# A change to a kernel

A Trainium2 kernel in Tile for eight cores. Each change is traced through the code before it is run; then its result is given, and at the end why.

## The inputs

From the reference program:

~~~python
D_MODEL = 1024
BATCH = 1
SEQ = 1024
DEPTH = 2
CHUNK = 64
Q_BLOCK = 128
D_MIX = D_MODEL
HEAD_DIM = 64
D_FOX = D_MIX // 2
FOX_HEADS = D_FOX // HEAD_DIM
D_S5 = D_MIX // 4
S5_GROUP_CH = 16
S5_GROUPS = D_S5 // S5_GROUP_CH
S5_STATE = 64
D_RET = D_MIX // 4
RET_HEADS = D_RET // HEAD_DIM
ROPE_BASE = 10000.0
EPS = 1e-6
SPLIT_SIZES = (D_FOX, D_FOX, D_FOX, FOX_HEADS, D_S5, D_RET, D_RET, D_RET, D_MIX)
D_IN_PROJ = 3 * D_FOX + FOX_HEADS + D_S5 + 3 * D_RET + D_MIX
kernel_name = 'hybrid_fox_s5_retention_block'
_drawn_inputs = setup_float32
def setup_float32(seed: int = 0) -> dict:
    key = jax.random.key(0)
    ks = jax.random.split(key, 17)
    f32 = jnp.float32
    x = jax.random.normal(ks[0], (BATCH, SEQ, D_MODEL), f32)
    norm_w = 1.0 + 0.02 * jax.random.normal(ks[1], (DEPTH, D_MODEL), f32)
    w_in = jax.random.normal(ks[2], (DEPTH, D_MODEL, D_IN_PROJ), f32) * D_MODEL ** -0.5
    fox_b_f = 3.0 + 0.5 * jax.random.normal(ks[3], (DEPTH, FOX_HEADS), f32)
    s5_a_re = -0.5 + 0.01 * jax.random.normal(ks[4], (DEPTH, S5_GROUPS, S5_STATE), f32)
    s5_a_im = (math.pi * jnp.arange(S5_STATE, dtype=f32)[None, None, :]
               + 0.01 * jax.random.normal(ks[5], (DEPTH, S5_GROUPS, S5_STATE), f32))
    s5_b_re = jax.random.normal(ks[6], (DEPTH, S5_GROUPS, S5_STATE, S5_GROUP_CH), f32) * (2 * S5_GROUP_CH) ** -0.5
    s5_b_im = jax.random.normal(ks[7], (DEPTH, S5_GROUPS, S5_STATE, S5_GROUP_CH), f32) * (2 * S5_GROUP_CH) ** -0.5
    s5_c_re = jax.random.normal(ks[8], (DEPTH, S5_GROUPS, S5_GROUP_CH, S5_STATE), f32) * S5_STATE ** -0.5
    s5_c_im = jax.random.normal(ks[9], (DEPTH, S5_GROUPS, S5_GROUP_CH, S5_STATE), f32) * S5_STATE ** -0.5
    s5_d = jax.random.normal(ks[10], (DEPTH, D_S5), f32)
    s5_log_dt = jax.random.uniform(ks[11], (DEPTH, S5_GROUPS), f32, math.log(1e-3), math.log(1e-1))
    s5_w_glu = jax.random.normal(ks[12], (DEPTH, D_S5, D_S5), f32) * D_S5 ** -0.5
    ret_gn_w = 1.0 + 0.02 * jax.random.normal(ks[13], (DEPTH, D_RET), f32)
    w_out = jax.random.normal(ks[14], (DEPTH, D_MIX, D_MODEL), f32) * (0.5 * D_MIX ** -0.5)
    final_norm_w = 1.0 + 0.02 * jax.random.normal(ks[15], (D_MODEL,), f32)
    return {'x': x, 'norm_w': norm_w, 'w_in': w_in, 'fox_b_f': fox_b_f,
            's5_a_re': s5_a_re, 's5_a_im': s5_a_im, 's5_b_re': s5_b_re, 's5_b_im': s5_b_im,
            's5_c_re': s5_c_re, 's5_c_im': s5_c_im, 's5_d': s5_d, 's5_log_dt': s5_log_dt,
            's5_w_glu': s5_w_glu, 'ret_gn_w': ret_gn_w, 'w_out': w_out, 'final_norm_w': final_norm_w}
def setup_float32(seed=0):
    import zlib
    import numpy as np
    out = dict(_drawn_inputs(seed))
    spreads = {}
    factors = {'norm_w': 5.652,
     's5_a_re': 64.0,
     's5_a_im': 64.0,
     's5_b_re': 64.0,
     's5_b_im': 64.0,
     's5_c_re': 64.0,
     's5_c_im': 64.0,
     's5_log_dt': 64.0,
     'ret_gn_w': 8.0,
     'final_norm_w': 8.195}
    for name, (base, spread) in spreads.items():
        noise = np.random.default_rng([zlib.crc32(name.encode()), seed]).standard_normal(out[name].shape)
        drawn = base * np.exp(spread * noise) if base else spread * noise
        out[name] = __import__('jax').numpy.asarray(drawn.astype(out[name].dtype))
    for name, factor in factors.items():
        out[name] = (out[name] * factor).astype(out[name].dtype)
    return out
def setup_inputs():
    return {k: jnp.asarray(v).astype(jnp.bfloat16) for k, v in setup_float32(0).items()}
~~~

## The kernel

This version passes the check below. Parts that the changes do not touch are left out, as marked.

~~~python
import math
import ml_dtypes
import numpy as np
import concourse.bass as bass
from concourse import mybir
AF = mybir.ActivationFunctionType
OP = mybir.AluOpType
AX = mybir.AxisListType.X
BF = mybir.dt.bfloat16
HF = mybir.dt.float16
F32 = mybir.dt.float32
ALL = ("core_a", "core_b", "hbm")
# ... lines 13 to 15 left out
def input_shard_spec():
    return {
# ... lines 18 to 23 left out
        "s5_d": (None, ALL),
        "s5_log_dt": (None, ALL),
    }
def _consts():
    bf, hf = ml_dtypes.bfloat16, np.float16
    c = {}
    eye = np.eye(128, dtype=np.float32)
# ... lines 31 to 37 stand in the diff
        d = m % 64
        perm[(m - d) + (d + 32) % 64, m] = 1.0
    isel = np.zeros((128, 8, 16), np.float32)
    for t in range(128):
        isel[t, t % 8, t // 8] = 1.0
    c["packh"] = np.concatenate([perm, isel.reshape(128, 128)], 1).astype(hf)
# ... lines 44 to 63 left out
def kernel(tc, ins, outs):
# ... lines 65 to 72 left out
    dma = nc.sync.dma_start
    dma2 = nc.scalar.dma_start
    cd = {k: nc.inline_tensor(val, name="cst_" + k) for k, val in _consts().items()}
    def after(inst, dep):
        tc.add_manual_dep(inst.ins, dep.ins.name,
                          mybir.DependencyInfo(mybir.DependencyClass.Sync, mybir.DependencyReason.DATA),
                          reason="keep the DMA queue free")
    with tc.sbuf_pool(name="sb", bufs=1) as sb, tc.sbuf_pool(name="wk", bufs=1) as wk, \
            tc.sbuf_pool(name="w2", bufs=2) as w2, \
            tc.psum_pool(name="psb", bufs=2) as psb, tc.psum_pool(name="pss", bufs=4) as pss:
        def big(name):
            return psb.tile([128, 1024], F32, name=name, tag="big")
        def sm(name, shape=(128, 512), dt=F32):
            return pss.tile(list(shape), dt, name=name, tag="sm")
        def T(name, shape, dt, tag=None):
            return wk.tile(list(shape), dt, name=name, tag=tag or name)
        xo = sb.tile([128, 1024], BF, name="xo")
        dma(out=xo[:], in_=x_in[0, bass.ds(pid * 128, 128), :])
        slow = dict(allow_slow_non_contiguous=True)
        identh = sb.tile([128, 128], HF, name="identh")
        are = sb.tile([128, 2], BF, name="are")
        aim = sb.tile([128, 2], BF, name="aim")
        ldt = sb.tile([128, 2], BF, name="ldt")
        nw = sb.tile([128, 2, 8], BF, name="nw")
        dma2(out=identh[:], in_=cd["identh"][:])
        dma2(out=are[:], in_=ins["s5_a_re"].rearrange("l g p -> (g p) l"), **slow)
        dma2(out=aim[:], in_=ins["s5_a_im"].rearrange("l g p -> (g p) l"), **slow)
        for gi in range(2):
# ... lines 101 to 113 stand in the diff
        W = []
        wg = sb.tile([128, 8, 1024], BF, name="wg")
        for l in range(2):
            W.append(dict(
                wa=sb.tile([128, 8, 416], BF, name=f"wa{l}"),
                wg=wg,
                wo=sb.tile([128, 8, 1024], BF, name=f"wo{l}"),
                glu=sb.tile([32, 8, 256], BF, name=f"glu{l}"),
                gn=sb.tile([128, 256], BF, name=f"gn{l}"),
# ... lines 123 to 128 stand in the diff
            segs = [(256, 2312 + hpid * 64 + own * 32, 32), (288, 2312 + hpid * 64 + 32 - own * 32, 32),
                    (320, 1544 + pid * 32, 32), (352, 1024 + pid * 64, 64),
                    (0, pid * 64, 64), (64, 512 + pid * 64, 64),
                    (128, 1800 + hpid * 64, 64), (192, 2056 + hpid * 64, 64)]
            return [eng(out=wa[:, :, dst:dst + n], in_=src[:, :, bass.ds(col, n)], allow_slow_non_contiguous=True)
                    for dst, col, n in segs]
        def load_wg(l):
            src = w_in[l, :, 2568:3592].rearrange("(k p) c -> p k c", p=128)
            return [dma(out=W[l]["wg"][:, 2 * i:2 * i + 2], in_=src[:, 2 * i:2 * i + 2]) for i in range(4)]
        def load_wo(l):
            src = ins["w_out"][l].rearrange("(k p) c -> p k c", p=128)
            r = [dma(out=W[l]["glu"][:], in_=ins["s5_w_glu"][l].rearrange("(r p) c -> p r c", p=32)),
                 dma(out=W[l]["gn"][:], in_=ins["ret_gn_w"][l:l + 1, :].partition_broadcast(128))]
            return r + [dma(out=W[l]["wo"][:, 2 * i:2 * i + 2], in_=src[:, 2 * i:2 * i + 2]) for i in (2, 3, 0, 1)]
# ... lines 143 to 162 stand in the diff
        dma(out=retf[:], in_=cd["retf"][bass.ds(hpid, 1)].rearrange("o p f -> (o p) f"))
        for s in range(4):
# ... lines 165 to 170 stand in the diff
        g.memset(halfpi[:], math.pi / 2)
        ones = sb.tile([128, 128], F32, name="ones")
        v.memset(ones[:], 1.0)
        qa = sb.tile([128, 1024], HF, name="qa")
        ka = sb.tile([128, 1024], HF, name="ka")
        v.memset(qa[64:128], 0.0)
        v.memset(ka[64:128], 0.0)
        v.memset(ka[96:97], -1.0)
        nat = sb.tile([128, 8, 161], HF, name="nat")
# ... lines 180 to 188 left out
        def tl(name, n=2, dt=F32):
            return sb.tile([128, n], dt, name=name)
        def cmul(e, or_, oi, ar, ai, br, bi, shape):
            n = int(np.prod(shape))
            tg = "v" if e is v else "g"
            def tmp(nm):
                t = T(nm + tg, [128, 256], F32)[:, 0:n]
                return t.rearrange("p (a b) -> p a b", b=shape[1]) if len(shape) == 2 else t
            t, t2, t3, t4 = (tmp(nm) for nm in ("cmt", "cmu", "cmv", "cmw"))
            e.tensor_tensor(t, ar, br, OP.mult)
            e.tensor_tensor(t2, ai, bi, OP.mult)
            e.tensor_tensor(t3, ar, bi, OP.mult)
            e.tensor_tensor(t4, ai, br, OP.mult)
            e.tensor_tensor(or_, t, t2, OP.subtract)
# ... lines 203 to 209 stand in the diff
            v.tensor_tensor(th[:], aim[:], dtt[:], OP.mult)
            v.tensor_tensor(ad[:], are[:], dtt[:], OP.mult)
            mag, mag8 = tl("mag"), tl("mag8")
            a.activation(mag[:], ad[:], AF.Exp)
            a.activation(mag8[:], ad[:], AF.Exp, scale=8.0)
            kk, rr = tl("kk"), tl("rr")
# ... lines 216 to 227 left out
            cs, sn = tl("cs"), tl("sn")
            a.activation(sn[:], rr[:], AF.Sin)
            a.activation(cs[:], ra[:], AF.Sin, scale=-1.0, bias=halfpi[:])
            pr = sb.tile([128, 2, 9], F32, name="pr")
            pi = sb.tile([128, 2, 9], F32, name="pi")
# ... lines 233 to 236 left out
            for n in (1, 2, 4):
                bc = [128, 2, n]
                cmul(v, pr[:, :, n + 1:2 * n + 1], pi[:, :, n + 1:2 * n + 1], pr[:, :, 1:n + 1], pi[:, :, 1:n + 1],
                     pr[:, :, n:n + 1].broadcast_to(bc), pi[:, :, n:n + 1].broadcast_to(bc), (2, n))
            den, lm, fr, fi, tt = tl("den"), tl("lm"), tl("fr"), tl("fi"), tl("tt")
# ... lines 242 to 246 left out
            v.tensor_tensor(fr[:], lm[:], are[:], OP.mult)
            v.tensor_tensor(tt[:], pi[:, :, 1], aim[:], OP.mult)
            v.tensor_tensor(fr[:], fr[:], tt[:], OP.add)
            v.tensor_tensor(fr[:], fr[:], den[:], OP.mult)
            v.tensor_tensor(fi[:], pi[:, :, 1], are[:], OP.mult)
            v.tensor_tensor(tt[:], lm[:], aim[:], OP.mult)
            v.tensor_tensor(fi[:], fi[:], tt[:], OP.subtract)
# ... lines 254 to 280 stand in the diff
            b3 = lambda t: t[:, l:l + 1].broadcast_to([128, 32])
            cmul(e, bb[:, 0], bb[:, 1], braw[:, l, 0], braw[:, l, 1], b3(sp_["fr"]), b3(sp_["fi"]), (32,))
            lb = sb.tile([128, 2, 15, 32], BF, name=f"lb{l}")
            e.memset(lb[:, :, 8:15, :], 0.0)
            f8 = [128, 8, 32]
            cmul(e, lb[:, 0, 0:8], lb[:, 1, 0:8], bb[:, 0].unsqueeze(1).broadcast_to(f8), bb[:, 1].unsqueeze(1).broadcast_to(f8),
                 pr[:, l, 7::-1].unsqueeze(2).broadcast_to(f8), pi[:, l, 7::-1].unsqueeze(2).broadcast_to(f8), (8, 32))
            ctp = sm("ctp", (128, 2, 32), BF)
            for ri in range(2):
                pe.transpose(ctp[:, ri], craw[:, l, ri], identb[0:32, 0:32])
            ctb = sb.tile([128, 2, 32], BF, name=f"ctb{l}")
            a.activation(ctb[:, 0], ctp[:, 0], AF.Copy)
            a.activation(ctb[:, 1], ctp[:, 1], AF.Copy, scale=-1.0)
            mo = sb.tile([128, 2, 8, 32], BF, name=f"mo{l}")
            cr_, cn_ = ctb[:, 0].unsqueeze(1).broadcast_to(f8), ctb[:, 1].unsqueeze(1).broadcast_to(f8)
            lr_, li_ = pr[:, l, 1:9].unsqueeze(2).broadcast_to(f8), pi[:, l, 1:9].unsqueeze(2).broadcast_to(f8)
# ... lines 297 to 308 stand in the diff
            lp = sm("lp", (128, 4, 128), BF)
            for st in range(2):
                for ri in range(2):
                    pe.transpose(lp[:, st * 2 + ri], lb[:, ri, 4 * st:4 * st + 4, :].rearrange("p s c -> p (s c)"), identb)
            a.activation(lbt[:].rearrange("p a b c -> p (a b) c"), lp[:], AF.Copy)
            toep = sb.tile([128, 2, 8, 32], BF, name=f"toep{l}")
            for st in range(2):
                tp = sm("tp", (128, 8, 32))
                t0 = 4 * st
                for t_ in range(t0, 8):
                    for ri in range(2):
                        j0 = 7 - t_ + 4 * st
                        pe.matmul(tp[:, t_], lhsT=lb[:, ri, j0:j0 + 4, :].rearrange("p s c -> p (s c)"),
                                  rhs=ctb[:, ri], start=(ri == 0), stop=(ri == 1))
                a.activation(toep[:, st, t0:8], tp[:, t0:8], AF.Copy)
            S5[l].update(lbt=lbt, toep=toep)
        xres = sb.tile([128, 1024], F32, name="xres")
        hall = [sb.tile([128, 8, 8, 128], HF, name=f"hall{l}") for l in range(2)]
        yf = [sb.tile([128, 8, 64], HF, name=f"yf{l}") for l in range(2)]
        yr = [sb.tile([128, 8, 32], HF, name=f"yr{l}") for l in range(2)]
# ... lines 329 to 331 left out
        with tc.collective(replica_groups=G, shared_outs=[t[:] for t in hall + yf + yr + y5 + lfr], sems=11) as cc:
# ... lines 333 to 336 left out
            def rstd2(ss, nm):
                t = T(nm + "t", [128, 1], F32)
                g.tensor_scalar(t[:], ss[:, 0:1], ss[:, 1:2], 1024.0 * EPS, OP.add, OP.add)
                r = T(nm + "r", [128, 1], F32)
                g.tensor_tensor(r[:], t[:], neghalf[:, 0:1], OP.pow)
                return r
            def norm_ag(l, x, ss):
# ... lines 344 to 350 stand in the diff
                for hh in range(2):
                    for k in range(4 * hh, 4 * hh + 4):
                        pe.transpose(hp[:, k], xn[:, 128 * k:128 * k + 128], identh[:])
                    last = v.tensor_tensor(hto[:, 4 * hh:4 * hh + 4], hp[:, 4 * hh:4 * hh + 4],
                                           nw[:, l, 4 * hh:4 * hh + 4].unsqueeze(2).broadcast_to([128, 4, 128]), OP.mult)
                n = cc.remote_dma_broadcast_einops(hall[l][:].rearrange("p r k t -> p r (k t)"),
                                                   hto[:].rearrange("p k t -> p (k t)"),
                                                   remote_sem=sems[4 * l], repeat="R p f -> S p R f")
                cc.wait_inc(sems[4 * l], n, acquire=[hall[l][:]])
                return hto, last
            def gates(l, hto):
# ... lines 362 to 369 left out
                sg = T("sg", [128, 1024], HF)
                v.scalar_tensor_tensor(sg[:], gt[:], 1.0, gp[:], OP.add, OP.mult)
                g.tensor_tensor(sg[:, 768:1024], sg[:, 768:1024], w["gn"][:], OP.mult)
                return sg
            def proj_nat(l, h, r2s):
                w = W[l]
                for r2 in r2s:
                    np_ = sm("np", (128, 2, 256))
                    for r in range(2):
# ... lines 379 to 395 stand in the diff
                    pe.matmul(fp[:], lhsT=hto[:, k], rhs=wf[:, l, k], start=(k == 0), stop=(k == 7))
                fl, mz, az, lo = (T(n_, [128, 8], F32) for n_ in ("fl", "mz", "az", "lo"))
                v.tensor_tensor(fl[:], fp[:], bfl[:, l], OP.add)
                v.scalar_tensor_tensor(az[:], fl[:], -1.0, fl[:], OP.mult, OP.min)
# ... lines 400 to 409 stand in the diff
                v.memset(ex[:, 0:1], 0.0)
                v.tensor_tensor_scan(ex[:, 1:8], ones[:, 0:7], lf[:, 0:7], 0.0, OP.mult, OP.add)
                cp = sm("cp", (128, 8))
                pe.matmul(cp[:], lhsT=tri[:], rhs=lf, start=True, stop=False)
                pe.matmul(cp[:], lhsT=ones[:], rhs=ex[:], start=False, stop=True)
                cf = T("cf", [128, 8], F32)
                v.tensor_scalar(cf[:], cp[:], 1.0 / 64, None, OP.mult)
                for i in range(3):
                    v.tensor_copy(cqk[:, :, i], cf[:])
# ... lines 419 to 439 stand in the diff
                        pe.matmul(zp[:, pl], lhsT=s5["lbt"][:, st, ri], rhs=U[:, st], start=(st == 0), stop=(st == 1))
# ... lines 441 to 456 stand in the diff
                        pe.matmul(yp[:, tt_], lhsT=s5["toep"][:, st, 4 * tt_:4 * tt_ + 4].rearrange("p t c -> p (t c)"),
                                  rhs=U[:, st], start=(st == 0), stop=False)
                    pe.matmul(yp[:, tt_], lhsT=s5["ddg"][:], rhs=U[:, tt_], start=False, stop=False)
                    for ri in range(2):
                        pe.matmul(yp[:, tt_], lhsT=s5["mo"][:, ri, 4 * tt_:4 * tt_ + 4].rearrange("p t c -> p (t c)"),
                                  rhs=X[:, ri], start=False, stop=(ri == 1))
# ... lines 463 to 470 stand in the diff
                    v.scalar_tensor_tensor(sv[:, :, q, :], y2[32 * q:32 * q + 32], 1.0, yp[32 * q:32 * q + 32],
                                           OP.add, OP.mult)
                n = cc.remote_dma_broadcast_einops(y5[l][:], s5s[:], remote_sem=sems[4 * l + 1],
# ... lines 474 to 527 stand in the diff
                v.tensor_scalar(mu[:], mu[:], 1.0 / 64, None, OP.mult)
                oc = T("oc", [128, 8, 64], F32)
# ... lines 530 to 540 stand in the diff
            mxa = T("mxa", [128, 8], HF)
            PAIRS = [(i, j) for i in range(8) for j in range(i + 1)]
# ... lines 543 to 549 stand in the diff
                pe.matmul(sn_[:, nk - 128:nk], lhsT=identb, rhs=maskn, start=False, stop=True)
                v.reduce_max(mxa[:, i:i + 1], sn_[:, 0:nk], axis=AX)
            def fox_max(hh):
                mxp = sm("mxp", (128, 4, 128), HF)
                for i in range(4):
                    pe.transpose(mxp[96:97, i], mxa[:, 4 * hh + i:4 * hh + i + 1], identh[:])
                v.tensor_copy(qa[96:97, 512 * hh:512 * hh + 512], mxp[96:97].rearrange("p a b -> p (a b)"))
            def fox_sT(c):
                sT = sm("sT", (128, 4, 128))
                for b_, (i, j) in enumerate(PAIRS[4 * c:4 * c + 4]):
                    pe.matmul(sT[:, b_], lhsT=ka[0:97, 128 * j:128 * j + 128], rhs=qa[0:97, 128 * i:128 * i + 128],
                              start=True, stop=(j < i))
                    if j == i:
                        pe.matmul(sT[:, b_], lhsT=identb, rhs=maskt, start=False, stop=True)
                P = w2.tile([128, 4, 128], BF, name="P", tag="P", bufs=4)
                a.activation(P[:], sT[:], AF.Exp, scale=64.0)
                return P
            def fox_pv(c, P, pvs):
                for b_, (i, j) in enumerate(PAIRS[4 * c:4 * c + 4]):
                    if i % 4 == 0 and j == 0:
                        pvs.append(sm("pv", (128, 4, 65)))
                    pe.matmul(pvs[-1][:, i % 4], lhsT=P[:, b_], rhs=nat[:, j, 96:161], start=(j == 0), stop=(j == i))
            def fox_norm(hh, pv, fs):
                rc = w2.tile([128, 4], F32, name="rc", tag="rc")
                v.reciprocal(rc[:], pv[:, :, 64])
                v.tensor_tensor(fs[:, 4 * hh:4 * hh + 4], pv[:, :, 0:64], rc[:].unsqueeze(2).broadcast_to([128, 4, 64]),
                                OP.mult)
            def glu(l, sg, yg):
                zg = sm("zg", (128, 256))
                for r in range(8):
                    pe.matmul(zg[:], lhsT=y5[l][:, r], rhs=W[l]["glu"][:, r], start=(r == 0), stop=(r == 7))
                tg = T("tg", [128, 256], HF)
                a.activation(tg[:], zg[:], AF.Tanh, scale=0.25)
                yn5 = sm("yn5", (128, 8, 32), BF)
                for r in range(8):
                    pe.transpose(yn5[:, r], y5[l][:, r], identb[0:32, 0:32])
                t5 = T("t5", [128, 256], BF)
                v.scalar_tensor_tensor(t5[:], tg[:], 1.0, yn5[:].rearrange("p r c -> p (r c)"), OP.add, OP.mult)
                v.tensor_tensor(yg[:, 512:768], t5[:], sg[:, 512:768], OP.mult)
            def outproj_part(l, yg, yT, po, ks, first, last):
# ... lines 590 to 599 left out
                if first:
                    for k in ks:
                        for nn in range(2):
                            pe.matmul(po[:, 512 * nn:512 * nn + 512], lhsT=yT[:, k], rhs=W[l]["wo"][:, k, 512 * nn:512 * nn + 512],
                                      start=(k == ks[0]), stop=False)
                else:
                    for nn in range(2):
# ... lines 607 to 676 stand in the diff
                for nn in range(2):
# ... lines 678 to 683 stand in the diff
            v.scalar_tensor_tensor(of[:], xres[:], rs[:], fw32[:], OP.mult, OP.mult)
# ... lines 685 to 687 stand in the diff
~~~

## The check

Each version is built for the chip and then run in the instruction-level simulator with its race detector on. The run must end, and the outputs must be finite and agree with the reference within bounds. A version can fail by a data race, a semaphore race, a deadlock, NaN or inf, wrong values, a read of memory that it has not written, or a refusal by the build. The simulator fills memory that was never written with NaN and refuses most reads of bytes that still belong to an earlier tile. Tile gives a tile its slot at its first write; tiles of one tag take their slots in the order in which the code first writes them, while other ready work may be reordered; a deadlock over slots is found when the kernel is built. The race detector takes semaphore waits and drains, with what follows from them, as order. Queue order serves between TensorE's matmuls and transposes, except in the row-tile case below; on another engine it does not order a compute instruction's write after an earlier compute instruction's read, whatever the distance. It also counts as data races, when nothing orders them, two engines on one PSUM bank and 32-partition quadrant, reads included; two matmuls from different row tiles of one tiling mode into one bank and quadrant; and two Pool instructions in which different Q7 cores both read or both write the same 16 partitions, the cores being counted from each operand's start partition. A wait on an engine's compute instruction covers its earlier compute instructions. Most reads of SBUF or PSUM bytes last written under another tensor's name are refused, padding included.

## Change 1, to the kernel above

~~~diff
--- before.py
+++ after.py
@@ -31,7 +31,10 @@
     i = np.arange(128)
     c["identh"] = eye.astype(hf)
     maskn = np.where(i[None, :] > i[:, None], -1e30, 0.0)
-    c["packb"] = np.concatenate([eye, maskn, maskn.T], 1).astype(bf)
+    grp = np.zeros((128, 4))
+    grp[0:64, 0] = grp[64:128, 1] = 1.0
+    grp[0:16, 2] = grp[16:32, 3] = 1.0
+    c["packb"] = np.concatenate([eye, maskn, maskn.T, grp], 1).astype(bf)
     c["tri"] = (i[:, None] <= i[None, :]).astype(np.float32)
     perm = np.zeros((128, 128), np.float32)
     for m in range(128):
@@ -101,13 +104,14 @@
             dma2(out=ldt[64 * gi:64 * gi + 64, :],
                  in_=ins["s5_log_dt"][:, gi:gi + 1].rearrange("l g -> g l").partition_broadcast(64), **slow)
         dma2(out=nw[:], in_=ins["norm_w"].rearrange("l (k p) -> p l k", p=128), **slow)
-        packb = sb.tile([128, 384], BF, name="packb")
+        packb = sb.tile([128, 388], BF, name="packb")
         packh = sb.tile([128, 256], HF, name="packh")
         tri = sb.tile([128, 128], F32, name="tri")
         rope = sb.tile([128, 2, 1024], HF, name="rope")
         retc = sb.tile([128, 256], HF, name="retc")
         retf = sb.tile([128, 2], F32, name="retf")
         identb, maskn, maskt = packb[:, 0:128], packb[:, 128:256], packb[:, 256:384]
+        gmask = sb.tile([128, 4], F32, name="gmask")
         perm, isel = packh[:, 0:128], packh[:, 128:256]
         cost, sint = rope[:, 0], rope[:, 1]
         dect, wqt = retc[:, 0:128], retc[:, 128:256]
@@ -123,6 +127,8 @@
             ))
         bfl = sb.tile([128, 2, 8], BF, name="bfl")
         wf = sb.tile([128, 2, 8, 8], BF, name="wf")
+        bcmp = sb.tile([128, 2, 2, 16], BF, name="bcmp")
+        ccmp = sb.tile([32, 2, 2, 64], BF, name="ccmp")
         def load_wa(l, eng=dma):
             wa = W[l]["wa"]
             src = w_in[l].rearrange("(k p) c -> p k c", p=128)
@@ -143,20 +149,15 @@
         dma(out=bfl[:], in_=ins["fox_b_f"][:, :].partition_broadcast(128), **slow)
         for l in range(2):
             dma(out=wf[:, l], in_=w_in[l, :, 1536:1544].rearrange("(k p) c -> p k c", p=128), **slow)
+        dma2(out=packb[:], in_=cd["packb"][:])
+        for ri, nm in enumerate(("re", "im")):
+            dma(out=bcmp[:, :, ri], in_=ins["s5_b_" + nm].rearrange("l g p h -> (g p) l h"), **slow)
+            dma(out=ccmp[:, :, ri], in_=ins["s5_c_" + nm].rearrange("l g h p -> (g h) l p"), **slow)
         load_wa(0)
         dma(out=tri[:], in_=cd["tri"][:])
-        dma(out=packb[:], in_=cd["packb"][:])
         braw = sb.tile([128, 2, 2, 32], BF, name="braw")
         craw = sb.tile([32, 2, 2, 128], BF, name="craw")
         draw = sb.tile([128, 2], BF, name="draw")
-        v.memset(braw[:], 0.0)
-        v.memset(craw[:], 0.0)
-        for gi in range(2):
-            for ri, nm in enumerate(("re", "im")):
-                dma(out=braw[64 * gi:64 * gi + 64, :, ri, 16 * gi:16 * gi + 16],
-                    in_=ins["s5_b_" + nm][:, gi].rearrange("l p h -> p l h"), **slow)
-                dma(out=craw[16 * gi:16 * gi + 16, :, ri, 64 * gi:64 * gi + 64],
-                    in_=ins["s5_c_" + nm][:, gi].rearrange("l h p -> h l p"), **slow)
         dma(out=packh[:], in_=cd["packh"][:])
         dma(out=rope[:], in_=cd["rope"].rearrange("p (a t) -> p a t", a=2))
         dma(out=retc[:], in_=cd["retc"][bass.ds(hpid, 1)].rearrange("o p f -> (o p) f"))
@@ -165,6 +166,7 @@
             dma(out=draw[32 * s:32 * s + 32, :], in_=ins["s5_d"].rearrange("l c -> c l"), **slow)
         fw = sb.tile([128, 1024], BF, name="fw")
         fw32 = sb.tile([128, 1024], BF, name="fw32")
+        gsc = sb.tile([64, 64, 7], F32, name="gsc")
         neghalf = sb.tile([128, 8], F32, name="neghalf")
         g.memset(neghalf[:], -0.5)
         halfpi = sb.tile([128, 1], F32, name="halfpi")
@@ -203,7 +205,35 @@
             e.tensor_tensor(oi, t3, t4, OP.add)
         S5 = [None, None]
         sp_ = {}
+        def s5_tables():
+            er, ei, cs, sn = (sp_[k] for k in ("er", "ei", "cs", "sn"))
+            qr, qi = [cs], [sn]
+            for n in range(3):
+                r2, i2 = tl(f"qr{n}"), tl(f"qi{n}")
+                cmul(v, r2[:], i2[:], qr[-1][:], qi[-1][:], qr[-1][:], qi[-1][:], (2,))
+                qr.append(r2)
+                qi.append(i2)
+            v.memset(er[:, :, 0:1], 1.0)
+            v.memset(ei[:, :, 0:1], 0.0)
+            v.tensor_copy(er[:, :, 1], qr[-1][:])
+            v.tensor_copy(ei[:, :, 1], qi[-1][:])
+            wr_, wi_ = qr[-1], qi[-1]
+            n = 2
+            while n < 128:
+                r2, i2 = tl(f"wr{n}"), tl(f"wi{n}")
+                cmul(v, r2[:], i2[:], wr_[:], wi_[:], wr_[:], wi_[:], (2,))
+                wr_, wi_ = r2, i2
+                bc = [128, 2, n]
+                cmul(v, er[:, :, n:2 * n], ei[:, :, n:2 * n], er[:, :, 0:n], ei[:, :, 0:n],
+                     wr_[:].unsqueeze(2).broadcast_to(bc), wi_[:].unsqueeze(2).broadcast_to(bc), (2, n))
+                n *= 2
+            v.tensor_copy(sp_["s2a"][:, :, 0], ei[:])
+            v.tensor_scalar(sp_["s2a"][:, :, 1], ei[:], -1.0, None, OP.mult)
         def s5_common():
+            v.tensor_copy(gmask[:], packb[:, 384:388])
+            for gi in range(2):
+                v.tensor_scalar(braw[:, :, :, 16 * gi:16 * gi + 16], bcmp[:], gmask[:, gi:gi + 1], None, OP.mult)
+                v.tensor_scalar(craw[:, :, :, 64 * gi:64 * gi + 64], ccmp[:], gmask[0:32, 2 + gi:3 + gi], None, OP.mult)
             dtt = tl("dtt")
             a.activation(dtt[:], ldt[:], AF.Exp)
             th, ad = tl("th"), tl("ad")
@@ -254,27 +284,8 @@
             v.tensor_tensor(fi[:], fi[:], den[:], OP.mult)
             er = sb.tile([128, 2, 128], F32, name="er")
             ei = sb.tile([128, 2, 128], F32, name="ei")
-            qr, qi = [cs], [sn]
-            for n in range(3):
-                r2, i2 = tl(f"qr{n}"), tl(f"qi{n}")
-                cmul(g, r2[:], i2[:], qr[-1][:], qi[-1][:], qr[-1][:], qi[-1][:], (2,))
-                qr.append(r2)
-                qi.append(i2)
-            g.memset(er[:, :, 0:1], 1.0)
-            g.memset(ei[:, :, 0:1], 0.0)
-            g.tensor_copy(er[:, :, 1], qr[-1][:])
-            g.tensor_copy(ei[:, :, 1], qi[-1][:])
-            wr_, wi_ = qr[-1], qi[-1]
-            n = 2
-            while n < 128:
-                r2, i2 = tl(f"wr{n}"), tl(f"wi{n}")
-                cmul(g, r2[:], i2[:], wr_[:], wi_[:], wr_[:], wi_[:], (2,))
-                wr_, wi_ = r2, i2
-                bc = [128, 2, n]
-                cmul(g, er[:, :, n:2 * n], ei[:, :, n:2 * n], er[:, :, 0:n], ei[:, :, 0:n],
-                     wr_[:].unsqueeze(2).broadcast_to(bc), wi_[:].unsqueeze(2).broadcast_to(bc), (2, n))
-                n *= 2
-            sp_.update(pr=pr, pi=pi, fr=fr, fi=fi, er=er, ei=ei, mag8=mag8)
+            s2a = sb.tile([128, 2, 2, 128], F32, name="s2a")
+            sp_.update(s2a=s2a, pr=pr, pi=pi, fr=fr, fi=fi, er=er, ei=ei, mag8=mag8, cs=cs, sn=sn)
         def s5_prep(l, e):
             pr, pi, er, ei, mag8 = (sp_[k] for k in ("pr", "pi", "er", "ei", "mag8"))
             bb = sb.tile([128, 2, 32], F32, name=f"bb{l}")
@@ -297,12 +308,9 @@
             cmul(e, mo[:, 1], mo[:, 0], cn_, cr_, lr_, li_, (8, 32))
             ddg = sb.tile([128, 128], BF, name=f"ddg{l}")
             g.tensor_tensor(ddg[:], identh[:], draw[:, l:l + 1].broadcast_to([128, 128]), OP.mult)
-            s2 = sb.tile([128, 2, 128], F32, name=f"s2_{l}")
-            g.tensor_copy(s2[:, 0], ei[:, l])
-            g.tensor_scalar(s2[:, 1], ei[:, l], -1.0, None, OP.mult)
             mg = sb.tile([128, 128], F32, name=f"mg{l}")
             g.tensor_copy(mg[:], mag8[:, l:l + 1].broadcast_to([128, 128]))
-            S5[l] = dict(lb=lb, ctb=ctb, ddg=ddg, mo=mo, er=er[:, l], ei=ei[:, l], s2=s2, mg=mg)
+            S5[l] = dict(lb=lb, ctb=ctb, ddg=ddg, mo=mo, er=er[:, l], mg=mg)
         def s5_prep_pe(l):
             lb, ctb = S5[l]["lb"], S5[l]["ctb"]
             lbt = sb.tile([128, 2, 2, 128], BF, name=f"lbT{l}")
@@ -344,7 +352,7 @@
                 rs = rstd2(ss, "rsn")
                 xn = T("xn", [128, 1024], HF, "xnn")
                 hp = sm("hp", (128, 8, 128), HF)
-                hto = w2.tile([128, 8, 128], HF, name="hto", tag="hto")
+                hto = w2.tile([128, 8, 128], HF, name="hto", tag="hto", bufs=1)
                 for hh in range(2):
                     c = slice(512 * hh, 512 * hh + 512)
                     v.tensor_scalar(xn[:, c], x[:, c], rs[:], 32.0, OP.mult, OP.mult)
@@ -379,17 +387,15 @@
                         for k in range(8):
                             pe.matmul(np_[:, r, 0:160], lhsT=h[:, 2 * r2 + r, k], rhs=w["wa"][:, k, 256:416],
                                       start=(k == 0), stop=(k == 7))
-                    if r2 % 2 == 0:
-                        a.activation(nat[:, 2 * r2:2 * r2 + 2, 0:160], np_[:, :, 0:160], AF.Copy)
-                    else:
-                        v.tensor_copy(nat[:, 2 * r2:2 * r2 + 2, 0:160], np_[:, :, 0:160])
-            def proj_chan(l, h, c0, nm):
-                p_ = big(nm)
-                for nn in range(2):
-                    for k in range(8):
-                        pe.matmul(p_[:, 512 * nn:512 * nn + 512], lhsT=W[l]["wa"][:, k, c0:c0 + 128],
-                                  rhs=h[:, 4 * nn:4 * nn + 4, k, :], start=(k == 0), stop=(k == 7))
-                return p_
+                    a.activation(nat[:, 2 * r2:2 * r2 + 2, 0:160], np_[:, :, 0:160], AF.Copy)
+            def proj_chan(l, h, c0, p_, nn):
+                for k in range(8):
+                    pe.matmul(p_[:, 512 * nn:512 * nn + 512], lhsT=W[l]["wa"][:, k, c0:c0 + 128],
+                              rhs=h[:, 4 * nn:4 * nn + 4, k, :], start=(k == 0), stop=(k == 7))
+            def qk_evac(qk, nn):
+                c = slice(512 * nn, 512 * nn + 512)
+                a.activation(qa[0:64, c], qk[0:64, c], AF.Copy, scale=1.0 / 64)
+                a.activation(ka[0:64, c], qk[64:128, c], AF.Copy, scale=0.125)
             def forget_send(l, hto):
                 fp = sm("fp", (128, 8))
                 for k in range(8):
@@ -400,10 +406,11 @@
                 v.tensor_scalar(mz[:], fl[:], 0.0, None, OP.min)
                 a.activation(az[:], az[:], AF.Exp)
                 a.activation(az[:], az[:], AF.Ln, bias=1.0)
-                v.tensor_tensor(lo[:], mz[:], az[:], OP.subtract)
+                last = v.tensor_tensor(lo[:], mz[:], az[:], OP.subtract)
                 n = cc.remote_dma_broadcast_einops(lfr[l][:], lo[:].unsqueeze(2), remote_sem=sems[9 + l],
                                                    rearrange="R p S f -> S p R f")
                 cc.wait_inc(sems[9 + l], n, acquire=[lfr[l][:]])
+                return last
             def forget(l):
                 lf = lfr[l][:, :, 0]
                 ex = T("ex", [128, 8], F32)
@@ -419,21 +426,24 @@
                     if i < 2:
                         v.tensor_tensor(cf[:], cf[:], cqk[:, :, i], OP.subtract)
                 v.tensor_scalar(cqk[:, :, 35:38], cqk[:, :, 0:3], -1.0, None, OP.mult)
+            def forget_rows():
                 p_ = sm("cqp", (128, 8, 128), HF)
                 for r in range(8):
                     pe.transpose(p_[64:102, r], cqk[:, r], identh[:])
                 a.activation(qa[64:70].rearrange("p (r t) -> p r t", r=8), p_[64:70], AF.Copy)
                 v.tensor_copy(ka[64:70].rearrange("p (r t) -> p r t", r=8), p_[96:102])
-            def s5_run(l):
-                s5 = S5[l]
+            Z = {}
+            def s5_a(l):
                 up = sm("up", (128, 2, 128))
                 for r in range(8):
                     for s in range(8):
                         pe.matmul(up[32 * (s % 4):32 * (s % 4) + 32, s // 4, 16 * r:16 * r + 16],
                                   lhsT=nat[:, r, 64:96], rhs=isel[:, 16 * s:16 * s + 16], start=True, stop=True,
                                   tile_position=(0, 32 * (s % 4)))
-                U = T("U", [128, 2, 128], HF)
-                a.activation(U[:], up[:], AF.Copy)
+                Z["U"] = T("U", [128, 2, 128], HF)
+                a.activation(Z["U"][:], up[:], AF.Copy)
+            def s5_b(l):
+                s5, U, s2 = S5[l], Z["U"], sp_["s2a"][:, l]
                 zp = sm("zp", (128, 3, 128))
                 for pl, ri in enumerate((0, 1, 0)):
                     for st in range(2):
@@ -441,16 +451,23 @@
                 t1, t2, ws = (T(n_, [128, 2, 128], F32) for n_ in ("t1", "t2", "ws"))
                 erb = s5["er"].unsqueeze(1).broadcast_to([128, 2, 128])
                 v.tensor_tensor(t1[:], zp[:, 0:2], erb, OP.mult)
-                v.tensor_tensor(t2[:], zp[:, 1:3], s5["s2"][:], OP.mult)
+                v.tensor_tensor(t2[:], zp[:, 1:3], s2, OP.mult)
                 g.tensor_tensor(t1[:], t1[:], t2[:], OP.add)
+                Z.update(t1=t1, t2=t2, ws=ws, erb=erb)
+            def s5_c(l):
+                s5, s2, t1, t2, ws = S5[l], sp_["s2a"][:, l], Z["t1"], Z["t2"], Z["ws"]
                 for ri in range(2):
                     v.tensor_tensor_scan(ws[:, ri], s5["mg"][:], t1[:, ri], 0.0, OP.mult, OP.add)
-                g.tensor_tensor(t1[:], ws[:], erb, OP.mult)
-                g.tensor_tensor(t2[:, 0], ws[:, 1], s5["s2"][:, 1], OP.mult)
-                g.tensor_tensor(t2[:, 1], ws[:, 0], s5["s2"][:, 0], OP.mult)
+                g.tensor_tensor(t1[:], ws[:], Z["erb"], OP.mult)
+                g.tensor_tensor(t2[:, 0], ws[:, 1], s2[:, 1], OP.mult)
+                g.tensor_tensor(t2[:, 1], ws[:, 0], s2[:, 0], OP.mult)
                 X = T("X", [128, 2, 128], BF)
-                g.memset(X[:, :, 0:1], 0.0)
+                if l == 0:
+                    g.memset(X[:, :, 0:1], 0.0)
                 g.tensor_tensor(X[:, :, 1:128], t1[:, :, 0:127], t2[:, :, 0:127], OP.add)
+                Z["X"] = X
+            def s5_d(l):
+                s5, U, X = S5[l], Z["U"], Z["X"]
                 yp = sm("yp", (128, 2, 128))
                 for tt_ in range(2):
                     for st in range(tt_ + 1):
@@ -463,8 +480,13 @@
                 y2 = T("y2", [128, 2, 128], F32, "t1")
                 a.activation(y2[:], yp[:], AF.Square)
                 g.tensor_scalar(y2[:], y2[:], 0.044715, 1.0, OP.mult, OP.add)
+                Z.update(yp=yp, y2=y2)
+            def s5_e(l):
+                yp, y2 = Z["yp"], Z["y2"]
                 v.tensor_tensor(y2[:], y2[:], yp[:], OP.mult)
                 a.activation(y2[:], y2[:], AF.Tanh, scale=math.sqrt(2.0 / math.pi))
+            def s5_f(l):
+                yp, y2 = Z["yp"], Z["y2"]
                 s5s = w2.tile([32, 8, 128], BF, name="s5s", tag="s5s", bufs=1)
                 sv = s5s[:].rearrange("p r (c t q) -> p t q (r c)", t=2, q=4)
                 for q in range(4):
@@ -474,54 +496,55 @@
                                                    rearrange="R p S f -> S p R f")
                 cc.wait_inc(sems[4 * l + 1], n, acquire=[y5[l][:]])
             R = {}
-            def ret_a(rp):
-                rx = T("rx", [128, 1024], HF)
-                a.activation(rx[:], rp[:], AF.Copy)
-                ra_ = T("ra_", [128, 1024], HF)
-                g.tensor_tensor(ra_[:], rx[:], cost, OP.mult)
-                rb_ = T("rb_", [128, 1024], HF)
-                for nn in range(2):
-                    swp = sm("swp")
-                    c = slice(512 * nn, 512 * nn + 512)
-                    pe.matmul(swp[:], lhsT=perm, rhs=rx[:, c], start=True, stop=True)
-                    v.tensor_tensor(rb_[:, c], swp[:], sint[:, c], OP.mult)
-                rq, rk, qp = (T(n_, [64, 1024], HF) for n_ in ("rq", "rk", "qp"))
-                v.tensor_tensor(rk[:], ra_[64:128], rb_[64:128], OP.add)
-                v.tensor_tensor(rq[:], ra_[0:64], rb_[0:64], OP.add)
-                g.tensor_tensor(qp[:].rearrange("p (r t) -> p r t", r=8), rq[:].rearrange("p (r t) -> p r t", r=8),
-                                wqt[0:64].unsqueeze(1).broadcast_to([64, 8, 128]), OP.mult)
-                R.update(rq=rq, rk=rk, qp=qp)
-            def ret_b():
-                rq, rk = R["rq"], R["rk"]
+            def ret_rx(rp, nn):
+                c = slice(512 * nn, 512 * nn + 512)
+                if nn == 0:
+                    R.update({n_: T(n_, [128, 1024], HF) for n_ in ("rx", "ra_", "rb_")})
+                    R.update({n_: T(n_, [64, 1024], HF) for n_ in ("rq", "rk", "qp")})
+                a.activation(R["rx"][:, c], rp[:, c], AF.Copy)
+                v.tensor_tensor(R["ra_"][:, c], R["rx"][:, c], cost[:, c], OP.mult)
+            def ret_swp(nn):
+                c = slice(512 * nn, 512 * nn + 512)
+                ra_, rb_, rq, rk, qp = (R[k] for k in ("ra_", "rb_", "rq", "rk", "qp"))
+                swp = sm("swp")
+                pe.matmul(swp[:], lhsT=perm, rhs=R["rx"][:, c], start=True, stop=True)
+                v.tensor_tensor(rb_[:, c], swp[:], sint[:, c], OP.mult)
+                v.tensor_tensor(rk[:, c], ra_[64:128, c], rb_[64:128, c], OP.add)
+                v.tensor_tensor(rq[:, c], ra_[0:64, c], rb_[0:64, c], OP.add)
+                g.tensor_tensor(qp[:, c].rearrange("p (r t) -> p r t", r=4), rq[:, c].rearrange("p (r t) -> p r t", r=4),
+                                wqt[0:64].unsqueeze(1).broadcast_to([64, 4, 128]), OP.mult)
+            def ret_k():
+                rk = R["rk"]
                 rkp = sm("rkp", (128, 8, 64), HF)
                 for r in range(8):
                     pe.transpose(rkp[:, r], rk[:, 128 * r:128 * r + 128], identh[0:64, 0:64])
-                rkn = T("rkn", [128, 8, 64], HF)
-                a.activation(rkn[:], rkp[:], AF.Copy, scale=retf[:, 0:1])
-                stp = sm("stp", (128, 7, 64))
+                R["rkn"] = T("rkn", [128, 8, 64], HF)
+                a.activation(R["rkn"][:], rkp[:], AF.Copy, scale=retf[:, 0:1])
+            def ret_st():
+                rkn = R["rkn"]
+                stp = sm("stp", (128, 64, 7))
                 for i in range(7):
-                    pe.matmul(stp[0:64, i], lhsT=rkn[:, i], rhs=nat[:, i, 0:64], start=True, stop=True)
-                st_ = T("st_", [64, 7, 64], HF)
-                v.tensor_copy(st_[:, 0], stp[0:64, 0])
-                for i in range(1, 7):
-                    v.scalar_tensor_tensor(st_[:, i], st_[:, i - 1], retf[0:64, 1:2], stp[0:64, i], OP.mult, OP.add)
-                As = []
-                for hh in range(2):
-                    sp = sm("sp", (128, 4, 128))
-                    for i in range(4):
-                        r = 4 * hh + i
-                        pe.matmul(sp[:, i], lhsT=rk[:, 128 * r:128 * r + 128], rhs=rq[:, 128 * r:128 * r + 128],
-                                  start=True, stop=True)
-                    A = w2.tile([128, 4, 128], HF, name="A", tag="A")
-                    v.tensor_tensor(A[:], sp[:], dect.unsqueeze(1).broadcast_to([128, 4, 128]), OP.mult)
-                    As.append(A)
-                R.update(st=st_, As=As)
-            def ret_c(l):
+                    pe.matmul(stp[0:64, :, i], lhsT=rkn[:, i], rhs=nat[:, i, 0:64], start=True, stop=True)
+                st_ = T("st_", [64, 64, 7], HF)
+                v.tensor_tensor_scan(st_[:].rearrange("p e i -> p (e i)"), gsc[:].rearrange("p e i -> p (e i)"),
+                                     stp[0:64].rearrange("p e i -> p (e i)"), 0.0, OP.mult, OP.add)
+                R.update(st=st_, As=[])
+            def ret_A(hh):
+                rq, rk = R["rq"], R["rk"]
+                sp = sm("sp", (128, 4, 128))
+                for i in range(4):
+                    r = 4 * hh + i
+                    pe.matmul(sp[:, i], lhsT=rk[:, 128 * r:128 * r + 128], rhs=rq[:, 128 * r:128 * r + 128],
+                              start=True, stop=True)
+                A = w2.tile([128, 4, 128], HF, name="A", tag="A")
+                v.tensor_tensor(A[:], sp[:], dect.unsqueeze(1).broadcast_to([128, 4, 128]), OP.mult)
+                R["As"].append(A)
+            def ret_o():
                 op_ = sm("op_", (128, 8, 64))
                 for r in range(8):
                     pe.matmul(op_[:, r], lhsT=R["As"][r // 4][:, r % 4], rhs=nat[:, r, 0:64], start=True, stop=(r == 0))
                     if r:
-                        pe.matmul(op_[:, r], lhsT=R["qp"][:, 128 * r:128 * r + 128], rhs=R["st"][:, r - 1],
+                        pe.matmul(op_[:, r], lhsT=R["qp"][:, 128 * r:128 * r + 128], rhs=R["st"][:, :, r - 1],
                                   start=False, stop=True)
                 mu = T("mu", [128, 8], F32)
                 v.reduce_sum(mu[:], op_[:], axis=AX)
@@ -530,11 +553,13 @@
                 v.tensor_tensor(oc[:], op_[:], mu[:].unsqueeze(2).broadcast_to([128, 8, 64]), OP.subtract)
                 sq = T("sq", [128, 8, 64], F32)
                 a.activation(sq[:], oc[:], AF.Square)
+                R.update(oc=oc, sq=sq)
+            def ret_n(l):
                 s2_ = T("s2_", [128, 8], F32)
-                v.reduce_sum(s2_[:], sq[:], axis=AX)
+                v.reduce_sum(s2_[:], R["sq"][:], axis=AX)
                 rg = rstd_of(s2_[:], 64.0, 8, "rg")
-                rs_ = w2.tile([128, 8, 32], HF, name="rsend", tag="rsend")
-                g.tensor_tensor(rs_[:], oc[:, :, 0:32], rg[:].unsqueeze(2).broadcast_to([128, 8, 32]), OP.mult)
+                rs_ = w2.tile([128, 8, 32], HF, name="rsend", tag="rsend", bufs=1)
+                g.tensor_tensor(rs_[:], R["oc"][:, :, 0:32], rg[:].unsqueeze(2).broadcast_to([128, 8, 32]), OP.mult)
                 n = cc.remote_dma_broadcast_einops(yr[l][:], rs_[:], remote_sem=sems[4 * l + 2],
                                                    rearrange="R p S f -> S p R f")
                 cc.wait_inc(sems[4 * l + 2], n, acquire=[yr[l][:]])
@@ -543,7 +568,7 @@
             def fox_nat(i):
                 qs = slice(128 * i, 128 * i + 128)
                 nk = 128 * (i + 1)
-                sn_ = big("sn_")
+                sn_ = sm("sn_") if i < 4 else big("sn_")
                 for c0 in range(0, nk, 512):
                     c1_ = min(nk, c0 + 512)
                     pe.matmul(sn_[:, c0:c1_], lhsT=qa[0:70, qs], rhs=ka[0:70, c0:c1_], start=True, stop=(c1_ != nk))
@@ -607,70 +632,97 @@
                         for k in ks:
                             pe.matmul(po[:, 512 * nn:512 * nn + 512], lhsT=yT[:, k], rhs=W[l]["wo"][:, k, 512 * nn:512 * nn + 512],
                                       start=False, stop=(k == ks[-1]))
+            sched = tc.manual_schedule(engines={mybir.EngineType.PE, mybir.EngineType.Activation,
+                                                mybir.EngineType.DVE, mybir.EngineType.Pool})
+            sched.__enter__()
             ss = T("ss", [128, 2], F32)
             for nn in range(2):
                 sumsq(xo, slice(512 * nn, 512 * nn + 512), ss, nn)
             x = xo
             for l in range(2):
                 hto, last = norm_ag(l, x, ss)
-                forget_send(l, hto)
+                lo = forget_send(l, hto)
                 if l == 0:
-                    a.activation(xres[:], xo[:], AF.Copy)
                     for d_ in load_wg(0) + load_wo(0):
-                        after(d_, last)
+                        after(d_, lo)
                     s5_common()
                     s5_prep(0, v)
+                    a.activation(xres[:], xo[:], AF.Copy)
+                    s5_tables()
+                    v.memset(gsc[:], 0.0)
+                    v.tensor_scalar(gsc[:, :, 1:7], gsc[:, :, 1:7], retf[0:64, 1:2], None, OP.add)
+                    s5_prep(1, g)
                 h = hall[l]
                 if l == 1:
                     sg = gates(l, hto)
-                s5_prep_pe(l)
+                    s5_prep_pe(l)
                 proj_nat(l, h, range(4))
+                rp, qk = big("rp"), big("qk")
+                proj_chan(l, h, 128, rp, 0)
+                ret_rx(rp, 0)
+                s5_a(l)
+                proj_chan(l, h, 128, rp, 1)
+                ret_rx(rp, 1)
+                if l == 0:
+                    s5_prep_pe(l)
+                s5_b(l)
+                ret_swp(0)
+                s5_c(l)
                 forget(l)
-                s5_run(l)
-                rp = proj_chan(l, h, 128, "rp")
-                ret_a(rp)
-                qk = proj_chan(l, h, 0, "qk")
-                for nn in range(2):
-                    c = slice(512 * nn, 512 * nn + 512)
-                    a.activation(qa[0:64, c], qk[0:64, c], AF.Copy, scale=1.0 / 64)
-                    v.tensor_scalar(ka[0:64, c], qk[64:128, c], 0.125, None, OP.mult)
+                proj_chan(l, h, 0, qk, 0)
+                qk_evac(qk, 0)
+                forget_rows()
+                ret_swp(1)
+                proj_chan(l, h, 0, qk, 1)
+                qk_evac(qk, 1)
                 fs = w2.tile([128, 8, 64], HF, name="fs", tag="fs", bufs=1)
                 yg = T("yg", [128, 1024], BF)
                 yT = T("yT", [128, 8, 128], BF)
+                ret_k()
                 for i in range(4):
                     fox_nat(i)
+                s5_d(l)
+                ret_st()
                 fox_max(0)
-                ret_b()
-                for i in range(4, 8):
-                    fox_nat(i)
-                fox_max(1)
-                ret_c(l)
+                fox_nat(4)
+                s5_e(l)
+                ret_A(0)
+                fox_nat(5)
+                s5_f(l)
+                ret_A(1)
+                fox_nat(6)
                 if l == 0:
                     sg = gates(l, hto)
+                Ps = [fox_sT(0), fox_sT(1)]
+                fox_nat(7)
+                ret_o()
+                fox_max(1)
                 pvs = []
-                P_ = fox_sT(0)
-                for c in range(9):
-                    Pn = fox_sT(c + 1) if c < 8 else None
-                    fox_pv(c, P_, pvs)
-                    P_ = Pn
-                    if c == 2:
-                        fox_norm(0, pvs[0], fs)
+                fox_pv(0, Ps[0], pvs)
+                Ps.append(fox_sT(2))
+                fox_pv(1, Ps[1], pvs)
+                ret_n(l)
+                Ps.append(fox_sT(3))
+                fox_pv(2, Ps[2], pvs)
+                fox_norm(0, pvs[0], fs)
+                for c in range(4, 9):
+                    Ps.append(fox_sT(c))
+                    if c == 5:
+                        glu(l, sg, yg)
+                    fox_pv(c - 1, Ps[c - 1], pvs)
+                po = big("po")
+                v.tensor_tensor(yg[:, 768:1024], yr[l][:].rearrange("p r c -> p (r c)"), sg[:, 768:1024], OP.mult)
+                fox_pv(8, Ps[8], pvs)
                 fox_norm(1, pvs[1], fs)
                 n = cc.remote_dma_broadcast_einops(yf[l][:], fs[:], remote_sem=sems[4 * l + 3],
                                                    rearrange="R p S f -> S p R f")
                 cc.wait_inc(sems[4 * l + 3], n, acquire=[yf[l][:]])
-                glu(l, sg, yg)
+                outproj_part(l, yg, yT, po, (4, 5, 6, 7), True, False)
                 if l == 0:
-                    s5_prep(1, g)
                     load_wa(1)
                     load_wg(1)
                     load_wo(1)
                     dma(out=fw[:], in_=ins["final_norm_w"].rearrange("(o d) -> o d", o=1).partition_broadcast(128))
-                v.tensor_tensor(yg[:, 768:1024], yr[l][:].rearrange("p r c -> p (r c)"), sg[:, 768:1024], OP.mult)
-                if l == 1:
-                    g.tensor_scalar(fw32[:], fw[:], 32.0, None, OP.mult)
-                po = big("po")
-                outproj_part(l, yg, yT, po, (4, 5, 6, 7), True, False)
                 v.tensor_tensor(yg[:, 0:512], yf[l][:].rearrange("p r c -> p (r c)"), sg[:, 0:512], OP.mult)
                 outproj_part(l, yg, yT, po, (0, 1, 2, 3), False, True)
                 ss = T("ss", [128, 2], F32)
@@ -678,6 +730,8 @@
                     c = slice(512 * nn, 512 * nn + 512)
                     v.tensor_tensor(xres[:, c], xres[:, c], po[:, c], OP.add)
                     sumsq(xres, c, ss, nn)
+                if l == 1:
+                    g.tensor_scalar(fw32[:], fw[:], 32.0, None, OP.mult)
                 x = xres
             rs = rstd2(ss, "rsf")
             of = T("of", [128, 1024], BF, "yg")
@@ -685,3 +739,4 @@
             n = cc.remote_dma_broadcast_einops(oall, of[:], remote_sem=sems[8], repeat="R p f -> S p R f")
             cc.wait_inc(sems[8], n, acquire=[hall[0][:]])
             dma(out=out[0].rearrange("(r p) d -> p r d", p=128), in_=oall)
+            sched.__exit__(None, None, None)
~~~

### Trace

1. Hunks in diff order.
- `packb` gains `grp`, 4 columns (384 to 388). New tiles `gmask`, `bcmp`, `ccmp`, `gsc`, `s2a`. `packb` moves to the `dma2` queue.
- The blocked loads and memsets of `braw`/`craw` go; masked multiplies in `s5_common` replace them. The tables move from Pool to DVE in `s5_tables`; `s2` becomes `s2a`.
- `hto` and `rsend` get `bufs=1`. `proj_chan` works by halves; `qk_evac` and `nat` evacuations go to ACT.
- `forget` and `s5_run` split into stages through `Z`; the memset of `X` column 0 is now under `if l == 0`. Retention splits through `R`; its state recurrence becomes one scan over `stp` (128,64,7).
- `fox_nat` uses tag `sm` for i < 4. `manual_schedule` covers PE, ACT, DVE and Pool; the main loop is reordered.

2. Are `braw` and `craw` right? `bcmp[:, :, ri]` is [128,2,16], fed from `"l g p h -> (g p) l h"`, 2·64 rows. For gi=0, `gmask[:, 0:1]` is 1 on rows 0-63, so columns 0-15 hold group 0 there and zero below; gi=1 fills columns 16-31 for rows 64-127. `craw` uses mask columns 2 and 3 over 32 rows in halves of 16. Every byte is written by the two trips, and `gmask` comes from `packb[:, 384:388]`, width 388. This matches the old layout.

3. Are the tables written before use? `s5_prep(0, v)` precedes `s5_tables()`, but it only stores the view `er=er[:, l]`; its computations use `pr`, `pi`, `fr`, `fi`, `mag8`. First data reads of `er` and `s2a` are in `s5_b`, after `s5_tables`. In the doubling, n runs 2, 4, ..., 64 and fills 2n columns, ending at 128. `s2a[:, l]` has planes ei and -ei, as `s2` had. `cmul` temporaries hold 256 columns, enough for 2·64.

4. Is the scan correct? `stp` takes 64·7·4 = 1792 bytes, inside one 2 KiB bank. Trips i=0, 3, 6 write columns e·7+i; each is a lone start/stop matmul, so clearing bits loses nothing. `gsc[:, :, 0]` is 0 and columns 1 to 6 hold `retf[0:64, 1:2]`, so the state resets at each e and then follows g·state + stp. `ret_o` reads `R["st"][:, :, r - 1]`, r=1..7, columns 0..6. One input is SBUF and the other PSUM, both at partition 0, so VectorE's limit of one PSUM tensor input is kept. The output is fp16; whether the builder objects to that depends on omitted lines or unseen behaviour, so nothing is claimed.

5. Do `sm` slots deadlock under fixed order? Four slots. `yp` lives from `s5_d` to `s5_f`; between come `stp`, `mxp`, `sp`, each drained by a DVE instruction that does not need a later PE one. In the Fox section `pv0` starts in chunk 0, and `pv1` in chunk 2, since pair 10 is (4,0). Live there: `pv0`, `pv1`, and `sT(3)`. `fox_norm(0)` then frees `pv0`. At c=5 there are `pv1`, `sT(5)`, `zg`, `yn5`: four at most. Each `sT` is freed by ACT. No wait reaches back to a later instruction.

6. `P` has 4 buffers: P0 to P3 are filled, and P4 needs `fox_pv(0)`, issued earlier. At c=8 `fox_sT(8)` needs P4 read by `fox_pv(4)`, issued at c=5. Closed.

7. Tag `big`, two slots: `rp` ends at `ret_rx(rp, 1)`, `qk` at the second `qk_evac`, then `sn_` for i=4..7, then `po`. All last readers precede the next need. The first half of `rp` is read by ACT while PE writes the second; a half is 512 fp32, one whole bank, and the Trainium skill's PSUM page puts the hazard within one bank and quadrant. Separate banks, no collision.

8. Does `fox_sT` run before its maxima? `fox_sT(0)` and `(1)` cover pairs 0-7, i ≤ 3, supplied by `fox_max(0)`. `fox_sT(2)` meets i=4 and comes after `fox_max(1)`. Closed.

9. Remote order: each core sends `lo` before `forget`, `s5s` before `glu`, and `rs_` in `ret_n` before reading `yr`. Each receive follows its own send in program order, so no cross-core circle appears. The `after(d_, lo)` dependency waits on a DVE result whose inputs `wf`, `bfl` were queued earlier on the same DMA queue.

10. Who writes column 0 of `X`? `X = T("X", [128, 2, 128], BF)` calls `wk.tile` at every `s5_c`, one buffer per tag. Layer 0: `g.memset(X[:, :, 0:1], 0.0)` and then columns 1-127 from the add, all 128 written. Layer 1: a new tile takes the same slot at its first write, which is now the add into `X[:, :, 1:128]`. The memset is skipped. Column 0 of both planes was last written by the layer-0 tile.

11. Is column 0 read in layer 1? `s5_d` runs `pe.matmul(yp[:, tt_], lhsT=s5["mo"]..., rhs=X[:, ri], ...)`, with `X[:, ri]` covering columns 0 to 127, for tt_=0,1 and ri=0,1. Nothing between writes column 0. The bytes would still hold zero, so the numbers would come out right, but the check refuses most reads of bytes belonging to an earlier tile. Both tiles are called "X"; the call is still a second tile, unlike `nat` or `qa`, which are made once in `sb` and persist. The finding stands unless the simulator identifies tiles only by this text name.

12. Other once-only initialisations: `gsc` is a single `sb` tile, safe. `y2` takes tag `t1` but is fully written by the Square. `rx`, `ra_`, `rb_`, `rq`, `rk`, `qp` are filled by both halves. `mxp` and `cqp` are read only on rows written. `fw32` is written before the final multiply reads it.

13. Weighing: no build cycle, collision or wrong index was found in the printed lines. The one fault is layer 1's read of `X[:, :, 0:1]`, certain on every schedule because no instruction writes it in that tile. The forecast is a refused read of another tile's bytes in the simulator; the residual doubt is the equal tile name and the unchanged zero.

Verdict before the run: it reads memory that it has not written, or goes out of bounds (chance of passing: 27 in 100).

### Result

The version read memory that it had not written, or went out of bounds.

~~~text
concourse.bass_interp.WorkerFailure: Worker process crashed during simulation: 1 (exit code 1), 2 (exit code 1), 3 (exit code 1), 4 (exit code 1), 5 (exit code 1), 6 (exit code 1), 7 (exit code 1), 8 (exit code 1)
Worker 1 raised RuntimeError: Attempt to read data for sbuf tensor X_1554 (id: 285) accessed memory that's potentially conflicting with
- X_847 (line 91, id: 226)
(The other workers' errors are in this exception's `raised`, and on stderr.)
~~~

## Trying a fix

Steps 10 and 11 found this fault. `X_1554` is the tile that layer 1's `T("X", ...)` makes in `s5_c`, `X_847` the layer-0 tile in the same slot, whose column 0 the matmuls of `s5_d` read. The memset has to run in both layers.

~~~diff
--- before.py
+++ after.py
@@ -463,6 +463,5 @@
                 g.tensor_tensor(t2[:, 1], ws[:, 0], s2[:, 0], OP.mult)
                 X = T("X", [128, 2, 128], BF)
-                if l == 0:
-                    g.memset(X[:, :, 0:1], 0.0)
+                g.memset(X[:, :, 0:1], 0.0)
                 g.tensor_tensor(X[:, :, 1:128], t1[:, :, 0:127], t2[:, :, 0:127], OP.add)
                 Z["X"] = X
~~~

With the memset in both layers, columns 0 to 127 of each `X` are written before `s5_d` reads them, and the added Pool write touches bytes that the add does not. It waits for layer 0's matmuls on the old tile, which precede it. No tile or space is added. The rest of layer 1 after this read has not been shown to run, so a later race or refused read could still appear. Chance of passing: 82 in 100.

The patched version passed the check.

The run confirms that writing column 0 in layer 1 removes the refused read, and that nothing later in the simulated run fails; a chip was not run. This cures the fault and gives up one part of the change, the skipped memset. "The memset has to run in both layers" is too strong: one `X` made once in `sb` could keep layer 0's zeros. The printed lines show no second place to mend.

## Why change 1 failed

The deciding rule is the check's: most reads of bytes last written under another tile are refused, the matmuls' read of `X[:, ri]` here among them. `X = T("X", [128, 2, 128], BF)` makes a new tile on each call, and the unconditional memset before the change protected each of them.

Only the checker objects. In the printed lines nothing else uses tag `"X"`, and no later instruction writes column 0, so the slot would still hold layer 0's zeros. The patch's memset writes those zeros again: it gives the new tile its own write and changes no value.

The trace in hindsight. The forecast was right, by the right cause. Steps 10 and 11 decided it.

Two statements are false, both harmless. Step 1: "`forget` and `s5_run` split into stages through `Z`". Only the `s5_` stages use `Z`; `forget_rows` takes `cqk` and uses no `Z`. Step 3: "First data reads of `er` and `s2a` are in `s5_b`". The doubling in `s5_tables` already reads `er[:, :, 0:n]`, after those columns are written; for `s2a` it holds.

The result settles step 11's doubt, "unless the simulator identifies tiles only by this text name": it tells the two tiles apart. Step 4 left the fp16 scan output open; the patched version keeps it and passes, so the build accepts it.

Step 7 rested partly on left-out lines: the lines of `gates` that make the tile `gp`, and may take a `big` slot for it, are not printed, so the turn of the `big` slots was not fully traced.

To carry over. When a change makes an initialising write run only on the first trip of a loop, check whether the tile is made once or anew on each trip: a new tile in the same slot does not inherit the old tile's bytes as far as the check is concerned, even where they are unchanged.
